# A change to a kernel

A Trainium2 kernel in raw Bass. Each change is traced through the code before it is run; then its result is given, and at the end why.

## The inputs

From the reference program:

~~~python
D_MODEL = 1024
BATCH = 1
SEQ = 512
DEPTH = 2
CHUNK = 64
Q_BLOCK = 128
ROPE_THETA = 10000.0
NORM_EPS = 1e-6
A_HEADS = 4
A_QK_DIM = 64
A_V_DIM = 2 * A_QK_DIM
B_HEADS = 8
B_Q_RANK = 256
B_KV_RANK = 128
B_NOPE_DIM = 64
B_ROPE_DIM = 32
B_V_DIM = 64
C_HEADS = 16
C_HEAD_DIM = 64
C_WIDTH = C_HEADS * C_HEAD_DIM
A_Q_COLS = A_HEADS * 2 * A_QK_DIM
A_V_COLS = A_HEADS * A_V_DIM
AB_IN_SPLITS = (A_Q_COLS, A_Q_COLS, A_V_COLS, B_Q_RANK, B_KV_RANK, B_ROPE_DIM)
AB_IN_DIM = sum(AB_IN_SPLITS)
AB_OUT_DIM = A_HEADS * A_V_DIM + B_HEADS * B_V_DIM
D_FF = ((8 * D_MODEL // 3 + 255) // 256) * 256
N_EVEN = (DEPTH + 1) // 2
N_ODD = DEPTH // 2
kernel_name = "hybrid_diff_mla_stickbreak_trunk"
_drawn_inputs = setup_inputs
def setup_inputs(seed: int = 0) -> dict:
    key = jax.random.key(seed)
    keys = list(jax.random.split(key, 32))
    def dense(shape, fan_in):
        return jax.random.normal(keys.pop(), shape, jnp.float32) * fan_in ** -0.5
    def gain(shape):
        return 1.0 + 0.02 * jax.random.normal(keys.pop(), shape, jnp.float32)
    return {
        "x": jax.random.normal(keys.pop(), (BATCH, SEQ, D_MODEL), jnp.float32),
        "norm_mix": gain((DEPTH, D_MODEL)),
        "norm_ffn": gain((DEPTH, D_MODEL)),
        "ab_w_in": dense((N_EVEN, D_MODEL, AB_IN_DIM), D_MODEL),
        "a_q_norm": gain((N_EVEN, A_QK_DIM)),
        "a_k_norm": gain((N_EVEN, A_QK_DIM)),
        "a_lambda": 0.1 * jax.random.normal(keys.pop(), (N_EVEN, 4, A_QK_DIM), jnp.float32),
        "a_out_norm": gain((N_EVEN, A_V_DIM)),
        "b_q_a_norm": gain((N_EVEN, B_Q_RANK)),
        "b_w_q_b": dense((N_EVEN, B_Q_RANK, B_HEADS * (B_NOPE_DIM + B_ROPE_DIM)), B_Q_RANK),
        "b_kv_a_norm": gain((N_EVEN, B_KV_RANK)),
        "b_w_kv_b": dense((N_EVEN, B_KV_RANK, B_HEADS * (B_NOPE_DIM + B_V_DIM)), B_KV_RANK),
        "b_q_nope_norm": gain((N_EVEN, B_NOPE_DIM)),
        "b_q_rope_norm": gain((N_EVEN, B_ROPE_DIM)),
        "b_k_nope_norm": gain((N_EVEN, B_NOPE_DIM)),
        "b_k_rope_norm": gain((N_EVEN, B_ROPE_DIM)),
        "ab_w_out": dense((N_EVEN, AB_OUT_DIM, D_MODEL), AB_OUT_DIM),
        "c_w_in": dense((N_ODD, D_MODEL, 3 * C_WIDTH), D_MODEL),
        "c_w_out": dense((N_ODD, C_WIDTH, D_MODEL), C_WIDTH),
        "ffn_w_gate": dense((DEPTH, D_MODEL, D_FF), D_MODEL),
        "ffn_w_up": dense((DEPTH, D_MODEL, D_FF), D_MODEL),
        "ffn_w_down": dense((DEPTH, D_FF, D_MODEL), D_FF),
    }
def setup_inputs(seed=0):
    import zlib
    import numpy as np
    out = dict(_drawn_inputs(seed))
    spreads = {}
    factors = {'norm_ffn': 3.15,
     'a_q_norm': 4.466,
     'a_k_norm': 5.018,
     'a_out_norm': 4.832,
     'b_q_a_norm': 8.0,
     'b_kv_a_norm': 8.0,
     'b_q_nope_norm': 8.0,
     'b_q_rope_norm': 8.0,
     'b_k_nope_norm': 8.0,
     'b_k_rope_norm': 8.0}
    for name, (base, spread) in spreads.items():
        noise = np.random.default_rng([zlib.crc32(name.encode()), seed]).standard_normal(out[name].shape)
        drawn = base * np.exp(spread * noise) if base else spread * noise
        out[name] = jnp.asarray(drawn.astype(out[name].dtype))
    for name, factor in factors.items():
        out[name] = (out[name] * factor).astype(out[name].dtype)
    return out
~~~

## The kernel

This version passes the check below. Parts that the changes do not touch are left out, as marked.

~~~python
import math
import numpy as np
import concourse.bass as bass
from concourse import mybir
F32 = mybir.dt.float32
F32R = mybir.dt.float32r
ALU = mybir.AluOpType
ACT = mybir.ActivationFunctionType
AX = mybir.AxisListType.X
P = 128
D = 1024
SEQ = 512
KT = D // P
NB = SEQ // P
# ... lines 15 to 19 left out
B_HEADS, B_NOPE, B_ROPE, B_V = 8, 64, 32, 64
B_QK = B_NOPE + B_ROPE
# ... lines 22 to 30 left out
LAT = B_QRANK + B_KVRANK + B_ROPE
# ... lines 32 to 51 left out
T_M = 0
T_Y = 48
T_A = 96
# ... lines 55 to 57 left out
Z_Q = 256
Z_K = 288
# ... lines 60 to 78 left out
Z_B = (Z_B0, Z_B1)
T_N = 544
def width_of(g):
    if g < G_PJ[0]:
        return 2 * LAT
    if G_B <= g < G_B + 4:
        return 4 * (B_NOPE + B_V) if (g - G_B) % 2 else 8 * B_QK
# ... lines 86 to 89 left out
def trunk(nc, xt, w_ab, w_in, w_down, mats, masks_a, masks_c, tabs, rows, vecs, out):
    cursor = [nc.sbuf_base]
    def place(name, shape, dt, at=None):
# ... lines 93 to 99 left out
    def pair(name, shape, at=None):
# ... lines 101 to 110 left out
    tiny, _ = place("tiny", [P, T_N], F32)
# ... lines 112 to 118 left out
    qb, _ = place("qb", [P, B_HEADS, NB, B_QK], F32)
    kb, _ = place("kb", [P, B_HEADS, NB, B_NOPE], F32)
# ... lines 121 to 130 left out
    tbq, _ = place("tbq", [P, NB, 2 * B_ROPE], F32)
    tbk, _ = place("tbk", [P, NB, 2 * B_ROPE], F32)
# ... lines 133 to 135 left out
    q0 = phase0 + 2 * half
    assert vb0 == phase0 + 2 * half + 4 * B_HEADS * NB * (B_QK + B_NOPE)
    latn, end = place("latn", [P, NB, LAT], F32, at=phase0 + half // 2)
    assert end <= phase0 + half - 4 * 2 * NB * B_ROPE
    t2b, _ = place("t2b", [P, 2 * NB * B_ROPE], F32, at=phase0 + half - 4 * 2 * NB * B_ROPE)
    lat_sq, end = place("lat_sq", [P, NB, LAT], F32, at=phase0 + half)
    bk_sq, end = place("bk_sq", [P, 2, 4 * B_NOPE], F32, at=phase0 + half + half // 2)
    pj_sq, end = place("pj_sq", [P, SEQ], F32, at=phase0 + 2 * half - 4 * SEQ)
    bq_sq, end = place("bq_sq", [P, 2, 4 * B_QK], F32, at=phase0 + half // 2)
    rawt, end = place("rawt", [P, NB * 2 * (A_DIM + B_ROPE)], F32, at=q0)
    rawg, end = place("rawg", [P, 4 * (A_DIM + B_ROPE)], F32, at=end)
    rawm, end = place("rawm", [P, 2, 256], F32, at=end)
    assert end <= q0 + 4 * B_HEADS * NB * B_QK
# ... lines 149 to 151 left out
    krs, end = place("krs", [P, NB, B_ROPE], F32, at=r0)
    krpad, end = place("krpad", [P, NB, B_QK], F32, at=end)
# ... lines 154 to 157 left out
    kb0 = q0 + 4 * B_HEADS * NB * B_QK
    vahi = [place(f"va{n}_hi", [P, NB, 2 * P], F32R, at=at)[0] for n, at in enumerate((q0, q0 + vsize))]
    valo = [place(f"va{n}_lo", [P, NB, 2 * P], F32R, at=at)[0] for n, at in enumerate((kb0, q0 + 2 * vsize))]
    (akhi, aklo), end = pair("ak", [P, SEQ], at=bq0)
    (aqhi, aqlo), end = pair("aq", [P, 2, SEQ], at=end)
    assert end <= bq0 + 4 * (4 * SEQ + 4 * NB * A_DIM + 4 * NB * B_ROPE)
# ... lines 164 to 197 left out
    def S(name):
        if name not in sems:
            sems[name] = nc.alloc_semaphore(name)
        return sems[name]
    def wait(eng, name, value):
        if not isinstance(value, int) or value > 0:
            eng.wait_ge(S(name), value)
    M = {n: mat[:, i, :] for i, n in enumerate(MATS)}
    def v(col, n=1, rows=P):
# ... lines 207 to 213 left out
    def at_norm(n, what, value):
        return S("norm_" + what), value + n * {"sq": KT, "hi": KT, "lo": KT, "sum": KT - 1}.get(what, 1)
# ... lines 216 to 219 left out
    def load_chunk(sp, g, s, src, width):
        wait(sp, "w_lo", g - (WSLOTS - 1))
        sp.dma_start(wraw[:, s, 0:width], src).then_inc(S(f"w_in{s}"), 16)
    def split_hi(act, g, s, use, width=W_IN):
        act.wait_ge(S(f"w_in{s}"), 16 * use)
        wait(act, "chunk_done", g - (WSLOTS - 1))
# ... lines 226 to 260 left out
    m_hi = [mhi[:, k, :] for k in range(KT)]
    m_lo = [mlo[:, k, :] for k in range(KT)]
    SUM = {n: i for i, n in enumerate(("x", "o0", "o1", "o2", "o3", "n1", "n2", "n3"))}
    ROOT = {n: i for i, n in enumerate(("lat", "b0", "b1", "q0", "k0", "k1", "q1", "o0", "o1", "o2", "o3", "n1", "n2",
                                        "n3"))}
    SPREAD = {n: i for i, n in enumerate(("o0", "o1", "o2", "o3", "n1", "n2", "n3"))}
    def rs_sum_pe(sources, cols, nh, b):
        for i in range(NB):
            for n, (src, rows) in enumerate(sources):
                last = nc.tensor.matmul(bank[b][:, i * nh:(i + 1) * nh], src[0:rows, i * P:(i + 1) * P],
                                        cols[0:rows, :], start=(n == 0), stop=(n == len(sources) - 1))
        last.then_inc(S("rs_sum"), 1)
    def rs_mean_dve(dve, name, scale, b):
        dve.wait_ge(S("rs_sum"), SUM[name] + 1)
        nc.vector.tensor_scalar(tiny[:, T_M:T_M + NB], bank[b][:, 0:NB], scale, EPS, ALU.mult,
                                ALU.add).then_inc(S("rs_mean"), 1)
    def rs_act(act, name, n):
        r = ROOT[name]
        m, y = tiny[:, T_M:T_M + n], tiny[:, T_Y:T_Y + n]
        act.wait_ge(S("rs_mean"), r + 1)
        nc.scalar.activation(y, m, ACT.Ln).then_inc(S("rs_ln"), 1)
        act.wait_ge(S("rs_ln"), r + 1)
        nc.scalar.activation(y, y, ACT.Exp, scale=-0.5).then_inc(S("rs_exp"), 1)
# ... lines 284 to 295 stand in the diff
            z = tiny[:, Z_O + i:Z_O + i + 1]
            last = nc.tensor.matmul(bank[b][:, i * P:(i + 1) * P], z.broadcast_to([P, P]), M["ident"], start=True,
                                    stop=True)
        last.then_inc(S("rs_spread"), 1)
    def norm_act(act, n, d):
        nc.scalar.activation(hhi[:, d, :], x[:, d, :], ACT.Copy,
                             scale=v(V_GAIN + KT * n + d)).then_inc(S("norm_hi"), 1)
        if d >= 2:
            act.wait_ge(*at_norm(n, "sum", max(1, d - 2)))
        nc.scalar.activation(sqn[:, d % 2, :], x[:, d, :], ACT.Square).then_inc(S("norm_sq"), 1)
    def norm_dve(dve, n, d):
        dve.wait_ge(*at_norm(n, "hi", d + 1))
        nc.vector.scalar_tensor_tensor(hlo[:, d, :], x[:, d, :], v(V_GAIN + KT * n + d), hhi[:, d, :],
                                       ALU.mult, ALU.subtract).then_inc(S("norm_lo"), 1)
    def norm_pool(pool, n, d):
        if d == 0:
            return
        pool.wait_ge(*at_norm(n, "sq", d + 1))
        if d > 1:
            pool.wait_ge(*at_norm(n, "sum", d - 1))
        nc.gpsimd.tensor_tensor(ssum[:], sqn[:, 0, :] if d == 1 else ssum[:], sqn[:, d % 2, :],
                                ALU.add).then_inc(S("norm_sum"), 1)
    def norm_sum_dve(dve, n, d):
# ... lines 319 to 323 left out
        nc.vector.tensor_tensor(ssum[:], sqn[:, 0, :] if d == 1 else ssum[:], sqn[:, d % 2, :],
                                ALU.add).then_inc(S("norm_sum"), 1)
# ... lines 326 to 328 left out
    def norm_rstd_dve(dve, n, b, meanwhile=None):
        rs_mean_dve(dve, f"n{n}", 1.0 / D, b)
        rs_newton_dve(dve, f"n{n}", NB, Z_O)
# ... lines 332 to 336 left out
    def need_h(pe, n):
        def first(kt):
            pe.wait_ge(*at_norm(n, "lo", kt + 1))
# ... lines 340 to 359 left out
    def out_dve(dve, g0, L, n):
        for d in range(KT):
            dve.wait_ge(S("chunk_done"), g0 + d + 1)
            nc.vector.tensor_tensor(x[:, d, :], bank[OUT_BANK[d % 2]][:], x[:, d, :],
                                    ALU.add).then_inc(S("out_x"), 1)
# ... lines 365 to 374 left out
    def ffn_pe(pe, L, n):
        g_first = (G_FFN0, G_FFN1)[L]
        for s in range(2):
            g0 = g_first + s * FFN_HALF
            def gate_up(f, j):
                for c in range(2):
# ... lines 381 to 385 left out
                    elif s:
# ... lines 387 to 420 left out
            def need_f(kt):
                pe.wait_ge(*at_net(L, "lo", s * HALF_F + kt + 1))
# ... lines 423 to 457 left out
    def ffn_dve(dve, L, n, n_next):
        g_first = (G_FFN0, G_FFN1)[L]
        norm_rstd_dve(dve, n, 7)
        for s in range(2):
# ... lines 462 to 475 left out
            for d in range(KT):
# ... lines 477 to 480 left out
                nc.vector.tensor_tensor(x[:, d, :], b[:], x[:, d, :], ALU.add).then_inc(S("net_x"), 1)
# ... lines 482 to 484 left out
    B_SCALE = B_QK ** -0.5
    LAT_AT = (0, B_QRANK, B_QRANK + B_KVRANK)
    LAT_N = (B_QRANK, B_KVRANK, B_ROPE)
# ... lines 488 to 491 left out
    def spread(ap, shape):
        return ap.broadcast_to(shape)
    def col(t, n=1):
        return tiny[:, t:t + n]
    def at_lat(i):
        return (S("lat"), i + 1) if i < NB - 1 else (S("chunk_done"), G_LAT + 4)
    def lat_pe(pe):
        for kt in range(KT):
            g, k = kt // 2, kt % 2
            c = slice(k * LAT, (k + 1) * LAT)
            pe.wait_ge(*at_norm(0, "lo", kt + 1))
# ... lines 503 to 529 left out
    def lat_mean_dve(dve):
        dve.wait_ge(S("rs_sum"), SUM["x"] + 1)
        nc.vector.tensor_scalar(col(T_M + 3 * NB, NB), bank[4][:, 0:NB], 1.0 / D, EPS, ALU.mult,
                                ALU.add).then_inc(S("l_eps"), 1)
        dve.wait_ge(S("l_eps"), 1)
        for t, scale in ((T_E, EPS), (T_EQ, EPS / A_SCALE ** 2)):
            nc.vector.tensor_scalar(col(t, NB), col(T_M + 3 * NB, NB), scale, None, ALU.mult).then_inc(S("l_eps"), 1)
        dve.wait_ge(S("l_eps"), 3)
        dve.wait_ge(S("l_sum"), NB)
        for j in range(3):
            last = nc.vector.scalar_tensor_tensor(col(T_M + j * NB, NB), col(T_LS + j * NB, NB), 1.0 / LAT_N[j],
                                                  col(T_E, NB), ALU.mult, ALU.add)
        last.then_inc(S("rs_mean"), 1)
    def lat_scale_dve(dve):
        for i in range(NB):
            if i == 0:
                dve.wait_ge(S("rs_root"), ROOT["lat"] + 1)
# ... lines 547 to 555 left out
    def lat_trans_pe(pe):
        for k in range(3):
            if k == 0:
                pe.wait_ge(S("l_q"), NB)
            elif k == 2:
# ... lines 561 to 573 left out
    def lat_lo_dve(dve, k):
        dve.wait_ge(S("l_hi"), k + 1)
        hi, lo = lat_parts(k)
        nc.vector.scalar_tensor_tensor(lo, bank[LAT_BANK[k]][:], v(LAT_V[k]), hi, ALU.mult,
                                       ALU.subtract).then_inc(S("l_lo"), 1)
    def rope_kr_dve(dve):
        dve.wait_ge(S("tabs"), 4)
        dve.wait_ge(S("l_kr"), NB)
        h = B_ROPE // 2
        t = t2b[:, 0:NB * B_ROPE].rearrange("p (i n) -> p i n", i=NB)
        o = krpad[:, :, B_NOPE:B_QK]
        nc.vector.memset(krpad[:, :, 0:B_NOPE], 0.0)
        nc.vector.tensor_tensor(t[:, :, 0:h], krs[:, :, h:B_ROPE], tbk[:, :, B_ROPE:B_ROPE + h],
                                ALU.mult).then_inc(S("kr_c"), 1)
        nc.vector.tensor_tensor(t[:, :, h:B_ROPE], krs[:, :, 0:h], tbk[:, :, B_ROPE + h:2 * B_ROPE],
                                ALU.mult).then_inc(S("kr_c"), 1)
        nc.vector.tensor_tensor(o, krs[:], tbk[:, :, 0:B_ROPE], ALU.mult).then_inc(S("kr_c"), 1)
        dve.wait_ge(S("kr_c"), 3)
        nc.vector.tensor_tensor(o, o, t, ALU.add).then_inc(S("kr"), 1)
    def kr_trans_pe(pe):
        pe.wait_ge(S("kr"), 1)
        pe.wait_ge(S("l_lo"), 1)
        for i in range(NB):
            last = nc.tensor.transpose(bank[LAT_BANK[0]][0:B_QK, i * P:(i + 1) * P], krpad[:, i, :], M["ident"])
        last.then_inc(S("kr_t"), 1)
    def kr_hi_act(act):
        act.wait_ge(S("kr_t"), 1)
        r = slice(B_NOPE, B_QK)
        nc.scalar.activation(bkhi[r, :], bank[LAT_BANK[0]][r, :], ACT.Copy).then_inc(S("kr_hi"), 1)
    def kr_lo_dve(dve):
        dve.wait_ge(S("kr_hi"), 1)
        r = slice(B_NOPE, B_QK)
        nc.vector.tensor_tensor(bklo[r, :], bank[LAT_BANK[0]][r, :], bkhi[r, :], ALU.subtract).then_inc(S("kr_lo"), 1)
    KV_BANK = (2, 3, 5)
    BQ_N, BKV_N = 4 * B_QK, 4 * (B_NOPE + B_V)
    def at_bq(hf, i):
        return (S("bq"), 3 * hf + i + 1) if i < NB - 1 else (S("chunk_done"), G_B + 2 * hf + 1)
    def at_bkv(hf, i):
        return (S("bkv"), 3 * hf + i + 1) if i < NB - 1 else (S("chunk_done"), G_B + 2 * hf + 2)
    def bq_pe(pe, hf, i):
        g, n = G_B + 2 * hf, NB * hf + i
# ... lines 615 to 626 left out
    def bkv_pe(pe, hf, i):
        g, n = G_B + 2 * hf + 1, NB * hf + i
# ... lines 629 to 638 left out
    def bq_act(act, hf, i):
        n = NB * hf + i
        act.wait_ge(*at_bq(hf, i))
# ... lines 642 to 645 left out
        nc.scalar.activation(qb[:, 4 * hf:4 * hf + 4, i, :], y, ACT.Copy).then_inc(S("bq_ev"), 1)
# ... lines 647 to 649 left out
    def bq_dve(dve, hf, i):
        dve.wait_ge(S("bq_sq"), NB * hf + i + 1)
        y = bq_sq[:, i % 2, :].rearrange("p (h n) -> p h n", h=4)
        nc.vector.reduce_sum(tiny[:, T_BS + 48 * hf + i:T_BS + 48 * hf + 16:NB], y[:, :, 0:B_NOPE], AX)
        nc.vector.reduce_sum(tiny[:, T_BS + 48 * hf + 32 + i:T_BS + 48 * hf + 48:NB], y[:, :, B_NOPE:B_QK], AX).then_inc(S("bq_sum"), 1)
    def bkv_act(act, hf, i):
        n = NB * hf + i
        act.wait_ge(*at_bkv(hf, i))
        c = slice(256 * hf, 256 * hf + 256)
        nc.scalar.activation(vbhi[:, i, c], bank[KV_BANK[n % 3]][:, 256:512], ACT.Copy)
        if n >= 2:
            act.wait_ge(S("bk_sum"), n - 1)
        nc.scalar.activation(bk_sq[:, i % 2, :], bank[KV_BANK[n % 3]][:, 0:256], ACT.Square).then_inc(S("bk_sq"), 1)
    def bkv_dve(dve, hf, i):
        n = NB * hf + i
        b = bank[KV_BANK[n % 3]]
        dve.wait_ge(S("bk_sq"), n + 1)
        nc.vector.tensor_copy(kb[:, 4 * hf:4 * hf + 4, i, :],
                              b[:, 0:256].rearrange("p (h n) -> p h n", h=4)).then_inc(S("bk_ev"), 1)
        c = slice(256 * hf, 256 * hf + 256)
        nc.vector.tensor_tensor(vblo[:, i, c], b[:, 256:512], vbhi[:, i, c], ALU.subtract).then_inc(S("bv_lo"), 1)
        nc.vector.reduce_sum(tiny[:, T_BS + 48 * hf + 16 + i:T_BS + 48 * hf + 32:NB], bk_sq[:, i % 2, :].rearrange("p (h n) -> p h n", h=4),
                             AX).then_inc(S("bk_sum"), 1)
# ... lines 673 to 712 stand in the diff
    def pj_of(i):
        return bank[PJ[i // 2]][:, 256 * (i % 2):256 * (i % 2) + 256]
    def pj_pe(pe, p, c, i):
        g = G_PJ[p] + c
        if i == 0:
            pe.wait_ge(S("w_lo"), g + 1)
        if c == 0 and p > 0 and i % 2 == 0:
            if p <= 4:
                pe.wait_ge(S("pj_c"), 2 * (p - 1) + i // 2 + 1)
            else:
                pe.wait_ge(S("va_lo"), NB * (p - 5) + i + 2)
        o = pj_of(i)
        for k in range(4):
            w = slice(256 * k, 256 * k + 256)
            nc.tensor.matmul(o, tok(hhi, 4 * c + k, i), whi[:, slot(g), w], start=(c == 0 and k == 0 and i % 2 == 0),
                             stop=False, skip_group_check=True)
            nc.tensor.matmul(o, tok(hlo, 4 * c + k, i), whi[:, slot(g), w], start=False, stop=False,
                             skip_group_check=True)
            last = nc.tensor.matmul(o, tok(hhi, 4 * c + k, i), wlo[:, slot(g), w], start=False,
                                    stop=(c == 1 and k == 3), skip_group_check=True)
        if i == NB - 1:
            last.then_inc(S("chunk_done"), 1)
        elif c == 1 and i == 1:
            last.then_inc(S("pj"), 1)
    def qk_act(act, p, t):
        n = 2 * p + t
        act.wait_ge(*at_pj(p, t))
        wait(act, "pj_sum", n)
# ... lines 741 to 743 left out
    def qk_dve(dve, p, t):
        dst, tab = qk_of(p)
        s = A_DIM // 2
        y = bank[PJ[t]][:].rearrange("p (i j n) -> p i j n", i=2, n=A_DIM)
        u = t2[:, 512 * t:512 * t + 512].rearrange("p (i j n) -> p i j n", i=2, n=A_DIM)
        o = dst[:, p % 2, 2 * t:2 * t + 2, :].rearrange("p i (j n) -> p i j n", n=A_DIM)
        def of(a, w):
            return spread(tab[:, 2 * t:2 * t + 2, a:a + w].rearrange("p i (j n) -> p i j n", j=1), [P, 2, 4, w])
        if t == 0:
            dve.wait_ge(S("tabs"), 4)
            wait(dve, "pj_add", p)
        dve.wait_ge(S("pj_sq"), 2 * p + t + 1)
        nc.vector.tensor_tensor(u[:, :, :, 0:s], y[:, :, :, s:2 * s], of(A_DIM, s), ALU.mult)
        nc.vector.tensor_tensor(u[:, :, :, s:2 * s], y[:, :, :, 0:s], of(A_DIM + s, s), ALU.mult)
        nc.vector.tensor_tensor(o, y, of(0, A_DIM), ALU.mult).then_inc(S("pj_c"), 1)
        nc.vector.reduce_sum(col(T_AS + 16 * p + 8 * t, 8), pj_sq[:].rearrange("p (j n) -> p j n", n=A_DIM),
                             AX).then_inc(S("pj_sum"), 1)
    def qk_add_pool(pool, p):
        pool.wait_ge(S("pj_c"), 2 * p + 2)
        dst, _ = qk_of(p)
        o = dst[:, p % 2, :, :].rearrange("p i n -> p (i n)")
        nc.gpsimd.tensor_tensor(o, o, t2[:], ALU.add).then_inc(S("pj_add"), 1)
    def k_scale_pool(pool, p):
        pool.wait_ge(S("pj_add"), p + 1)
        pool.wait_ge(S("rs_root"), ROOT[GROUPS[p]] + 1)
        o = ka[:, p - 2, :, :].rearrange("p i (j n) -> p (i j) n", n=A_DIM)
        z = col(Z_K + 16 * (p - 2), 16).rearrange("p (n o) -> p n o", o=1)
# ... lines 771 to 776 stand in the diff
                                       col(T_AS + 16 * p, 16).rearrange("p (i j) -> p i j", i=NB), 1.0 / n, e, ALU.mult,
                                       ALU.add).then_inc(S("rs_mean"), 1)
    def va_act(act, p, t):
        act.wait_ge(*at_pj(p, t))
        for i in (2 * t, 2 * t + 1):
            nc.scalar.activation(vahi[p - 4][:, i, :], pj_of(i), ACT.Copy,
                                 scale=col(Z_LAT + 3 * NB + i)).then_inc(S("va_hi"), 1)
    def va_dve(dve, p, t):
        dve.wait_ge(S("va_hi"), NB * (p - 4) + 2 * t + 2)
        for i in (2 * t, 2 * t + 1):
            nc.vector.scalar_tensor_tensor(valo[p - 4][:, i, :], pj_of(i), col(Z_LAT + 3 * NB + i),
                                           vahi[p - 4][:, i, :], ALU.mult, ALU.subtract).then_inc(S("va_lo"), 1)
    PO = (0, 256, 512, 896)
    PT_AT = ((0, 0, SEQ), (SEQ, P, SEQ), (SEQ + 384 + P, P, SEQ))
    V_AT = (0, SEQ, SEQ + 384 + 256, SEQ + 384)
    def p_of(t, b):
        return t[:, PO[b]:PO[b] + SW[b]]
    def pt_trans_pe(pe):
        for c, blocks in enumerate((((0, 0), (1, 0), (2, 0), (3, 0)), ((1, 1), (2, 1), (3, 1)), ((3, 3), (2, 2), (3, 2)))):
            for n, (b, kb) in enumerate(blocks):
                at = (4 - len(blocks) + n) * P
                last = nc.tensor.transpose(bank[c][:, at:at + P], pn[:, PO[b] + kb * P:PO[b] + (kb + 1) * P], M["ident"])
            last.then_inc(S("h_t"), 1)
    def pt_parts(t, c):
        at, lo, hi = PT_AT[c]
        return t[:, at:at + hi - lo], bank[c][:, lo:hi]
    def b_score_of(b):
        return (bank[0][:, 0:256], bank[0][:, 256:512], bank[1][:, 0:384], bank[2][:])[b]
    def b_scores_pe(pe, u):
# ... lines 806 to 811 left out
        for b in range(NB):
            o, w = b_score_of(b), SW[b]
            for n, (a, c) in enumerate(((bqhi, bkhi), (bqhi, bklo), (bqlo, bkhi))):
                nc.tensor.matmul(o, a[0:B_QK, b * P:(b + 1) * P], c[0:B_QK, 0:w], start=(n == 0), stop=False,
# ... lines 816 to 830 left out
    def b_inv_dve(dve, u, c):
        b, n = B_MAX[c]
        dve.wait_ge(S("h_e"), NB * u + b + n)
        nc.vector.reciprocal(col(T_R + b, n), col(T_L + b, n)).then_inc(S("h_r"), 1)
# ... lines 835 to 850 left out
    def b_values_pe(pe, u, kb):
        pe.wait_ge(S("h_plo"), 3 * u + min(kb + 1, 3))
        if kb == 0:
            wait(pe, "h_mlo", u)
# ... lines 855 to 869 left out
    def b_qk_pe(pe, u):
        pe.wait_ge(S("b_qk"), u // 2 + 1)
        pe.wait_ge(S("b_nope"), 2 * (u // 2) + 2)
# ... lines 873 to 876 left out
        for i in range(NB):
            last = nc.tensor.transpose(bank[TRQ][0:B_QK, i * P:(i + 1) * P], qb[:, u, i, :], M["ident"])
# ... lines 879 to 883 left out
        for i in range(NB):
            last = nc.tensor.transpose(bank[TRK][0:B_NOPE, i * P:(i + 1) * P], kb[:, u, i, :], M["ident"])
        last.then_inc(S("h_kt"), 1)
    def b_qk_act(act, u):
        act.wait_ge(S("h_qt"), u + 1)
        nc.scalar.activation(bqhi[0:B_QK, :], bank[TRQ][0:B_QK, :], ACT.Copy,
                             scale=tiny[0:B_QK, T_BQ:T_BQ + 1]).then_inc(S("h_qhi"), 1)
        act.wait_ge(S("h_kt"), u + 1)
        nc.scalar.activation(bkhi[0:B_NOPE, :], bank[TRK][0:B_NOPE, :], ACT.Copy,
                             scale=v(V_BK, rows=B_NOPE)).then_inc(S("h_khi"), 1)
    def b_qk_dve(dve, u):
        dve.wait_ge(S("h_qhi"), u + 1)
        nc.vector.scalar_tensor_tensor(bqlo[0:B_QK, :], bank[TRQ][0:B_QK, :], tiny[0:B_QK, T_BQ:T_BQ + 1], bqhi[0:B_QK, :],
                                       ALU.mult, ALU.subtract).then_inc(S("h_qlo"), 1)
        dve.wait_ge(S("h_khi"), u + 1)
        nc.vector.scalar_tensor_tensor(bklo[0:B_NOPE, :], bank[TRK][0:B_NOPE, :], v(V_BK, rows=B_NOPE),
                                       bkhi[0:B_NOPE, :], ALU.mult, ALU.subtract).then_inc(S("h_klo"), 1)
# ... lines 901 to 929 left out
    def zq(u, b, j=0, n=1):
        return col(Z_Q + 16 * (u // 2) + 4 * b + 2 * (u % 2) + j, n)
    def a_max_dve(dve, u, b):
# ... lines 933 to 942 left out
        if b == 0 and u % 2 == 0:
            dve.wait_ge(S("rs_root"), ROOT[GROUPS[u // 2]] + 1)
# ... lines 945 to 951 left out
    def a_probs_dve(dve, u, c):
# ... lines 953 to 960 left out
        for k in range(b, b + n):
            nc.vector.scalar_tensor_tensor(p_of(pn, k), p_of(e1, k), col(T_RHO + k), p_of(pn, k), ALU.mult,
                                           ALU.add).then_inc(S("h_p"), 1)
        if c == 2:
            l0 = tiny[:, T_L:T_L + 8:2]
            nc.vector.scalar_tensor_tensor(col(T_L0, NB), l0, EPS, l0, ALU.mult, ALU.mult).then_inc(S("a_l0"), 1)
# ... lines 967 to 977 left out
    def a_values_pe(pe, u, kb):
# ... lines 979 to 984 left out
        hi, lo = vahi[u // 2], valo[u // 2]
        c = slice(P * (u % 2), P * (u % 2) + P)
        for n, (a, t) in enumerate(((hi, pthi), (hi, ptlo), (lo, pthi))):
# ... lines 988 to 991 left out
    def a_qk_pe(pe, u):
# ... lines 993 to 996 left out
        else:
            pe.wait_ge(*at_a("qlo", 2 * u))
            pe.wait_ge(*at_a("klo", u))
            wait(pe, "a_on", u - 1)
# ... lines 1001 to 1013 left out
        nc.scalar.activation(akhi[:], bank[TRK][:], ACT.Copy).then_inc(S("h_khi"), 1)
    def a_qk_dve(dve, u):
        for j in range(2):
            dve.wait_ge(*at_a("qhi", 2 * u + j + 1))
            r = slice(64 * j, 64 * j + 64)
            nc.vector.tensor_tensor(aqlo[r, j, :], bank[TRQ][r, :], aqhi[r, j, :], ALU.subtract).then_inc(S("h_qlo"), 1)
        dve.wait_ge(*at_a("khi", u + 1))
        nc.vector.tensor_tensor(aklo[:], bank[TRK][:], akhi[:], ALU.subtract).then_inc(S("h_klo"), 1)
    def a_zero_dve(dve):
        dve.wait_ge(S("h_s"), 3 * B_HEADS)
        for t in (aqhi, aqlo):
            nc.vector.memset(t[64:128, 0, :].bitcast(F32), 0.0)
            nc.vector.memset(t[0:64, 1, :].bitcast(F32), 0.0)
    def a_osq_act(act, u):
        act.wait_ge(*at_a("o", u + 1))
        nc.scalar.activation(osq[:], bank[OUT][:], ACT.Square).then_inc(S("a_osq"), 1)
        if u:
            act.wait_ge(*at_a("mlo", u))
        nc.scalar.activation(on[:], bank[OUT][:], ACT.Copy, scale=col(T_OG)).then_inc(S("a_og"), 1)
    def a_osum_pe(pe, u):
        pe.wait_ge(S("a_osq"), u + 1)
        if u < A_HEADS - 1:
            pe.wait_ge(*at_a("klo", u + 2))
        rs_sum_pe([(osq, P)], M["ones"][:, 0:1], 1, TRK)
# ... lines 1038 to 1043 stand in the diff
        if u < A_HEADS - 1:
            pe.wait_ge(*at_a("qlo", 2 * u + 4))
        rs_spread_pe(pe, f"o{u}", TRQ)
    def a_on_dve(dve, u):
        dve.wait_ge(S("rs_spread"), SPREAD[f"o{u}"] + 1)
        dve.wait_ge(S("a_og"), u + 1)
        nc.vector.tensor_tensor(on[:], on[:], bank[TRQ][:], ALU.mult).then_inc(S("a_on"), 1)
    def a_mhi_act(act, u):
        act.wait_ge(S("a_on"), u + 1)
        nc.scalar.activation(mhi[:, u, :], on[:], ACT.Copy).then_inc(S("h_mhi"), 1)
    def a_mlo_dve(dve, u):
        dve.wait_ge(*at_a("mhi", u + 1))
        nc.vector.tensor_tensor(mlo[:, u, :], on[:], mhi[:, u, :], ALU.subtract).then_inc(S("h_mlo"), 1)
    def out_step_pe(g, e, b, k, first, start, stop):
        w = slice((4 * e + k) * P, (4 * e + k + 1) * P)
        nc.tensor.matmul(b, whi[:, slot(g), w], mhi[:, first + k, :], start=start, stop=False)
        nc.tensor.matmul(b, whi[:, slot(g), w], mlo[:, first + k, :], start=False, stop=False)
        return nc.tensor.matmul(b, wlo[:, slot(g), w], mhi[:, first + k, :], start=False, stop=stop)
    def ob_pe(pe, u, e):
        g = G_OB + u
        pe.wait_ge(S("w_lo"), g + 1)
        if u == 0 and e == 0:
            pe.wait_ge(S("h_mlo"), B_HEADS)
            pe.wait_ge(S("va_lo"), 2 * NB)
# ... lines 1068 to 1072 left out
    def ob_dve(dve, u, e):
# ... lines 1074 to 1078 left out
        nc.vector.tensor_tensor(x[:, d, :], bank[7][:], x[:, d, :], ALU.add).then_inc(S("ob_x"), 1)
    OA_BANK = (6, 7, 2, OUT)
    def oa_pe(pe, d, tiles):
        g, e, b = G_OA + d // 2, d % 2, bank[OA_BANK[d % 4]][:]
        if tiles[0] == 0:
# ... lines 1084 to 1086 left out
            elif d == 0:
                pe.wait_ge(*at_a("mlo", A_HEADS - 1))
            elif d == 1:
                pe.wait_ge(S("ob_x"), KT)
            elif d == 3:
# ... lines 1092 to 1098 left out
    def oa_dve(dve, d):
# ... lines 1100 to 1103 left out
        nc.vector.tensor_tensor(x[:, d, :], bank[OA_BANK[d % 4]][:], x[:, d, :], ALU.add).then_inc(S("out_x"), 1)
# ... lines 1105 to 1120 left out
    def c_proj_pe(pe, u, t, n=None):
        c = "qkv".index(t)
# ... lines 1123 to 1133 left out
        for kb in range(NB):
# ... lines 1135 to 1152 left out
    def c_chain_dve(dve, u, j, b):
# ... lines 1154 to 1157 left out
        nc.vector.scalar_tensor_tensor(cs[:, r], z, 0.0, ca[j][:, r], ALU.max, ALU.add).then_inc(S(f"c_sp{j}"), 1)
# ... lines 1159 to 1164 left out
        for kb in range(NB):
# ... lines 1166 to 1193 left out
        for kb in range(NB):
# ... lines 1195 to 1201 left out
    def c_y_dve(dve, u, t):
        c = "qkv".index(t)
# ... lines 1204 to 1245 left out
    def c_v_dve(dve, u):
        dve.wait_ge(S("c_vhi"), u + 1)
        src, hi, lo = c_v_parts()
        nc.vector.tensor_tensor(lo, src, hi, ALU.subtract).then_inc(S("c_vlo"), 1)
    with nc.Block() as block:
# ... lines 1251 to 1299 left out
        def _(pool):
# ... lines 1301 to 1303 left out
                    with pool.Fori(0, loops) as i:
                        for j in range(WSLOTS):
                            split_lo(pool, i * WSLOTS + (g0 + j), slot(g0 + j), width)
                else:
                    loops = 0
                for k in range(loops * WSLOTS, n):
                    split_lo(pool, g0 + k, slot(g0 + k), width)
            def lo(g):
                split_lo(pool, g, slot(g), width_of(g))
            def table(dst, at, gain_at, n):
                nc.gpsimd.tensor_tensor(dst[:], rawt[:, at:at + NB * n].rearrange("p (i n) -> p i n", i=NB),
                                        spread(rawg[:, gain_at:gain_at + n].rearrange("p (i n) -> p i n", i=1),
                                               [P, NB, n]), ALU.mult).then_inc(S("tabs"), 1)
            for g in range(5):
                lo(g)
            pool.wait_ge(S("tabs_in"), 16)
            pool.wait_ge(S("rows_in"), 16)
            table(tbk, NB * 2 * A_DIM, 4 * A_DIM + 2 * B_ROPE, 2 * B_ROPE)
            lo(5)
            table(tq, 0, 0, 2 * A_DIM)
            table(tk, 0, 2 * A_DIM, 2 * A_DIM)
            table(tbq, NB * 2 * A_DIM, 4 * A_DIM, 2 * B_ROPE)
            for g in range(6, 10):
# ... lines 1327 to 1339 stand in the diff
                    qk_add_pool(pool, 1 + u // 2)
                elif u in (3, 5):
                    k_scale_pool(pool, (u + 1) // 2)
            for u in range(A_HEADS):
                lo(22 + u)
            lo(26)
            for d in range(KT):
                norm_pool(pool, 1, d)
                if d % 2:
                    lo(G_OA + 3 + d // 2)
            for L, g_first in ((0, G_FFN0), (1, G_FFN1)):
                run(g_first + 3, 2 * HALF_F - 3, W_IN)
                run(g_first + 2 * HALF_F, KT, W_DOWN)
                run(g_first + FFN_HALF, 2 * HALF_F, W_IN)
                gd = g_first + FFN_HALF + 2 * HALF_F
                run(gd, 3, W_DOWN)
                for d in range(KT):
                    if L == 0:
                        norm_pool(pool, 2, d)
                    if gd + d + 3 < N_CHUNKS:
                        split_lo(pool, gd + d + 3, slot(gd + d + 3), width_of(gd + d + 3))
                if L == 0:
                    run(G_C + 3, 3 * C_PAIRS - 3, W_IN)
# ... lines 1363 to 1367 left out
        def _(act):
# ... lines 1369 to 1382 left out
            nc.scalar.activation(tiny[:, T_LE:T_LE + 2], bank[5][:, 0:2], ACT.Exp).then_inc(S("lam_exp"), 1)
# ... lines 1384 to 1400 left out
            rs_act(act, "b0", 48)
# ... lines 1402 to 1407 left out
            rs_act(act, "b1", 48)
# ... lines 1409 to 1413 left out
            for u in range(B_HEADS):
# ... lines 1415 to 1426 left out
                if u in (1, 3, 5):
                    rs_act(act, {1: "q0", 3: "k0", 5: "k1"}[u], 16)
# ... lines 1429 to 1435 left out
                if u == 6:
                    rs_act(act, "q1", 16)
# ... lines 1438 to 1522 left out
        def _(dve):
# ... lines 1524 to 1526 left out
            nc.vector.tensor_tensor(tiny[:, T_LP:T_LP + 1], v(V_LAM), v(V_LAM + 1), ALU.mult).then_inc(S("lam_prod"), 1)
            nc.vector.tensor_tensor(tiny[:, T_LP + 1:T_LP + 2], v(V_LAM + 2), v(V_LAM + 3),
                                    ALU.mult).then_inc(S("lam_prod"), 1)
            nc.vector.tensor_scalar(tiny[:, T_OG:T_OG + 1], v(V_AO), 1.0 - LAM0, None,
                                    ALU.mult)
            nc.vector.tensor_scalar(tiny[:, T_BQ:T_BQ + 1], v(V_BQ), B_SCALE, None, ALU.mult)
# ... lines 1533 to 1539 left out
            lat_mean_dve(dve)
            rs_newton_dve(dve, "lat", 16, Z_LAT)
            lat_scale_dve(dve)
            dve.wait_ge(S("lam_exp"), 1)
            nc.vector.tensor_tensor(tiny[:, T_LD:T_LD + 1], tiny[:, T_LE + 1:T_LE + 2], tiny[:, T_LE:T_LE + 1],
                                    ALU.subtract).then_inc(S("lam"), 1)
            dve.wait_ge(S("lam"), 1)
            nc.vector.tensor_scalar(tiny[:, T_NLAM:T_NLAM + 1], tiny[:, T_LD:T_LD + 1], -LAM0, None,
                                    ALU.add).then_inc(S("lam"), 1)
            dve.wait_ge(S("lam"), 2)
            dve.wait_ge(S("masks_in"), 16)
            nc.vector.tensor_copy(cmask[:], rawm[:]).then_inc(S("cmask"), 1)
            lat_lo_dve(dve, 0)
            lat_lo_dve(dve, 1)
            rope_kr_dve(dve)
            lat_lo_dve(dve, 2)
            for t in range(2):
                qk_dve(dve, 0, t)
            for i in range(NB):
                bq_dve(dve, 0, i)
            for i in range(NB):
                bkv_dve(dve, 0, i)
            b_mean_dve(dve, 0)
# ... lines 1563 to 1578 stand in the diff
            for u in range(B_HEADS):
                b_max_dve(dve, u, 0)
                if u:
                    b_out_dve(dve, u - 1)
                b_max_dve(dve, u, 1)
                b_max_dve(dve, u, 2)
                if u in (1, 3, 5):
# ... lines 1586 to 1612 stand in the diff
                    va_dve(dve, 2 + u // 2, 0)
            for u in range(A_HEADS):
                a_max_dve(dve, u, 0)
                if u == 0:
                    b_out_dve(dve, B_HEADS - 1)
                a_max_dve(dve, u, 1)
                if u:
                    a_omean_dve(dve, u - 1)
                if u == 0:
                    va_dve(dve, 5, 1)
                a_max_dve(dve, u, 2)
                if u:
                    rs_newton_dve(dve, f"o{u - 1}", NB, Z_O)
                a_max_dve(dve, u, 3)
                a_probs_dve(dve, u, 0)
                a_probs_dve(dve, u, 1)
                if u:
                    a_on_dve(dve, u - 1)
                a_probs_dve(dve, u, 2)
                if u:
                    a_mlo_dve(dve, u - 1)
                ob_dve(dve, u, 0)
                if u < A_HEADS - 1:
# ... lines 1636 to 1641 left out
            rs_newton_dve(dve, f"o{u}", NB, Z_O)
# ... lines 1643 to 1653 left out
            def c_out(u, j):
                dve.wait_ge(S("c_lower"), u * 2 + (j + 1))
                r = slice(C_DIM * j, C_DIM * (j + 1))
                nc.vector.tensor_tensor(co[r, :], bank[CO][0:C_DIM, :], co[r, :], ALU.add).then_inc(S("c_out"), 1)
# ... lines 1658 to 1694 left out
                    c_out_lo(u, 0)
                if nxt is None:
                    c_out(u, 1)
                    c_out_lo(u, 1)
            c_dve(None, 0)
            c_dve(0, 1)
            with dve.Fori(1, C_PAIRS - 1) as i:
                c_dve(i, i + 1)
            c_dve(C_PAIRS - 1, None)
            out_dve(dve, G_OUT1, 1, 3)
            ffn_dve(dve, 1, 3, None)
        @block.tensor
        def _(pe):
            def keep_busy(n):
                for _ in range(n):
                    nc.tensor.matmul(bank[7][:], zeros[:, 0:P], zeros[:, 0:SEQ], start=True, stop=True)
            pe.wait_ge(S("zeros"), 1)
            keep_busy(10)
            lat_pe(pe)
            pe.wait_ge(S("mat_in"), 16)
            pe.wait_ge(S("lam_prod"), 2)
            nc.tensor.matmul(bank[5][:, 0:2], M["ones"], tiny[:, T_LP:T_LP + 2], start=True,
                             stop=True).then_inc(S("lam_sum"), 1)
# ... lines 1718 to 1726 stand in the diff
            kr_trans_pe(pe)
            for i in range(NB):
                bkv_pe(pe, 0, i)
            for i in range(NB):
                bq_pe(pe, 1, i)
            for i in range(NB):
                bkv_pe(pe, 1, i)
            for i in range(NB):
                pj_pe(pe, 1, 0, i)
            b_qk_pe(pe, 0)
            for i in range(NB):
                pj_pe(pe, 1, 1, i)
            for u in range(B_HEADS):
                p, c = 2 + u // 2, u % 2
                b_scores_pe(pe, u)
                if u < B_HEADS - 1:
                    b_qk_pe(pe, u + 1)
                else:
                    a_qk_pe(pe, 0)
                pj_pe(pe, p, c, 0)
                pj_pe(pe, p, c, 1)
                pj_pe(pe, p, c, 2)
                b_ptrans_pe(pe, u)
                pj_pe(pe, p, c, 3)
# ... lines 1751 to 1820 left out
def constants():
# ... lines 1822 to 1840 left out
    tabs = np.concatenate([table(A_DIM // 2), table(B_ROPE // 2)], axis=1)
    return mats, masks_a, masks_c, tabs
def layout(i):
# ... lines 1844 to 1857 left out
    wkv = a["b_w_kv_b"][0].reshape(B_KVRANK, B_HEADS, B_NOPE + B_V)
    b = []
    for hf in range(2):
        h = slice(4 * hf, 4 * hf + 4)
        b.append(tokens(wq[:, hf * 4 * B_QK:(hf + 1) * 4 * B_QK], 2))
        b.append(np.concatenate([wkv[:, h, 0:B_NOPE].reshape(1, P, -1), wkv[:, h, B_NOPE:].reshape(1, P, -1)], axis=2))
# ... lines 1864 to 1886 left out
    gains_row = np.broadcast_to(np.concatenate(grow)[None, :], (P, 4 * (A_DIM + B_ROPE)))
# ... lines 1888 to 1893 left out
    vecs[:B_NOPE, V_BQ], vecs[B_NOPE:B_QK, V_BQ] = a["b_q_nope_norm"][0], 1.0
    vecs[:B_NOPE, V_BK] = a["b_k_nope_norm"][0]
# ... lines 1896 to 1912 left out
~~~

## The check

Each version is built for the chip and then run in the instruction-level simulator with its race detector on. The run must end, and the outputs must be finite and agree with the reference within bounds. A version can fail by a data race, a semaphore race, a deadlock, NaN or inf, wrong values, a read of memory that it has not written, or a refusal by the build. The simulator fills memory that was never written with NaN and refuses most reads of bytes that still belong to an earlier tile. The race detector takes semaphore waits and drains, with what follows from them, as order. Queue order serves between TensorE's matmuls and transposes, except in the row-tile case below; on another engine it does not order a compute instruction's write after an earlier compute instruction's read, whatever the distance. It also counts as data races, when nothing orders them, two engines on one PSUM bank and 32-partition quadrant, reads included; two matmuls from different row tiles of one tiling mode into one bank and quadrant; and two Pool instructions in which different Q7 cores both read or both write the same 16 partitions, the cores being counted from each operand's start partition. A wait on an engine's compute instruction covers its earlier compute instructions. Most reads of SBUF or PSUM bytes last written under another tensor's name are refused, padding included.

## Change 1, to the kernel above

~~~diff
--- before.py
+++ after.py
@@ -284,12 +284,27 @@
     def rs_newton_dve(dve, name, n, at):
         r = ROOT[name]
         m, y, a = (tiny[:, t:t + n] for t in (T_M, T_Y, T_A))
+        n_before = 2 * (r if r < ROOT["b0"] else r - len(POOL_ROOTS))
         dve.wait_ge(S("rs_exp"), r + 1)
+        wait(dve, "rs_root", r)
         nc.vector.scalar_tensor_tensor(a, m, -0.5, y, ALU.mult, ALU.mult).then_inc(S("rs_step"), 1)
-        dve.wait_ge(S("rs_step"), 2 * r + 1)
+        dve.wait_ge(S("rs_step"), n_before + 1)
         nc.vector.tensor_tensor(a, a, y, ALU.mult).then_inc(S("rs_step"), 1)
-        dve.wait_ge(S("rs_step"), 2 * r + 2)
+        dve.wait_ge(S("rs_step"), n_before + 2)
         nc.vector.scalar_tensor_tensor(tiny[:, at:at + n], a, 1.5, y, ALU.add, ALU.mult).then_inc(S("rs_root"), 1)
+    POOL_ROOTS = ("b0", "b1", "q0", "k0", "k1", "q1")
+    def rs_newton_pool(pool, name, n, at):
+        r, i = ROOT[name], 3 * POOL_ROOTS.index(name)
+        m, y, a = (tiny[:, t:t + n] for t in (T_M, T_Y, T_A))
+        pool.wait_ge(S("rs_exp"), r + 1)
+        pool.wait_ge(S("rs_root"), r)
+        nc.gpsimd.tensor_tensor(a, m, y, ALU.mult).then_inc(S("rs_pool"), 1)
+        pool.wait_ge(S("rs_pool"), i + 1)
+        nc.gpsimd.tensor_tensor(a, a, y, ALU.mult).then_inc(S("rs_pool"), 1)
+        pool.wait_ge(S("rs_pool"), i + 2)
+        nc.gpsimd.tensor_scalar(a, a, -0.5, 1.5, ALU.mult, ALU.add).then_inc(S("rs_pool"), 1)
+        pool.wait_ge(S("rs_pool"), i + 3)
+        nc.gpsimd.tensor_tensor(tiny[:, at:at + n], a, y, ALU.mult).then_inc(S("rs_root"), 1)
     def rs_spread_pe(pe, name, b):
         pe.wait_ge(S("rs_root"), ROOT[name] + 1)
         for i in range(NB):
@@ -673,40 +688,37 @@
     def b_mean_dve(dve, hf):
         dve.wait_ge(S("bq_sum"), NB * hf + NB)
         dve.wait_ge(S("bk_sum"), NB * hf + NB)
+        dve.wait_ge(S("rs_root"), ROOT[f"b{hf}"])
         nc.vector.scalar_tensor_tensor(col(T_M, 32), col(T_BS + 48 * hf, 32), 1.0 / B_NOPE, spread(col(T_EPS), [P, 32]),
                                        ALU.mult, ALU.add)
         nc.vector.scalar_tensor_tensor(col(T_M + 32, 16), col(T_BS + 48 * hf + 32, 16), 1.0 / B_ROPE,
                                        spread(col(T_EPS), [P, 16]), ALU.mult, ALU.add).then_inc(S("rs_mean"), 1)
-    def b_pair_dve(dve, pr):
+    def b_pair_pool(pool, pr):
         hf, h, z = pr // 2, 2 * pr, Z_B[pr // 2] + 8 * (pr % 2)
-        dve.wait_ge(S("rs_root"), ROOT[f"b{hf}"] + 1)
-        dve.wait_ge(S("bq_ev"), NB * hf + NB)
+        pool.wait_ge(S("rs_root"), ROOT[f"b{hf}"] + 1)
+        pool.wait_ge(S("bq_ev"), NB * hf + NB)
+        pool.wait_ge(S("bk_ev"), NB * hf + NB)
+        wait(pool, "b_rope", 4 * pr)
         q = qb[:, h:h + 2, :, :]
         s, c = B_ROPE // 2, B_NOPE
         t = t2b[:].rearrange("p (h i n) -> p h i n", h=2, i=NB)
         def tab(a, n):
             return spread(tbq[:, :, a:a + n].rearrange("p (o i) n -> p o i n", o=1), [P, 2, NB, n])
         def root(at, n):
-            return spread(col(z + at, 8).rearrange("p (h i o) -> p h i o", h=2, o=1), [P, 2, NB, n])
-        nc.vector.tensor_tensor(t[:, :, :, 0:s], q[:, :, :, c + s:B_QK], tab(B_ROPE, s), ALU.mult).then_inc(S("b_rope"), 1)
-        nc.vector.tensor_tensor(t[:, :, :, s:B_ROPE], q[:, :, :, c:c + s], tab(B_ROPE + s, s),
+            return spread(col(z + at, 8).rearrange("p (j o) -> p j o", o=1), [P, 8, n])
+        def flat(t, a, b):
+            return t[:, h:h + 2, :, a:b].rearrange("p h i n -> p (h i) n")
+        nc.gpsimd.tensor_tensor(t[:, :, :, 0:s], q[:, :, :, c + s:B_QK], tab(B_ROPE, s), ALU.mult).then_inc(S("b_rope"), 1)
+        nc.gpsimd.tensor_tensor(t[:, :, :, s:B_ROPE], q[:, :, :, c:c + s], tab(B_ROPE + s, s),
                                 ALU.mult).then_inc(S("b_rope"), 1)
-        dve.wait_ge(S("b_rope"), 4 * pr + 2)
-        nc.vector.tensor_tensor(q[:, :, :, c:B_QK], q[:, :, :, c:B_QK], tab(0, B_ROPE), ALU.mult).then_inc(S("b_rope"), 1)
-        dve.wait_ge(S("b_rope"), 4 * pr + 3)
-        nc.vector.tensor_tensor(q[:, :, :, c:B_QK], q[:, :, :, c:B_QK], t, ALU.add).then_inc(S("b_rope"), 1)
-        dve.wait_ge(S("b_rope"), 4 * pr + 4)
-        nc.vector.tensor_tensor(q[:, :, :, c:B_QK], q[:, :, :, c:B_QK], root(32, B_ROPE),
-                                ALU.mult).then_inc(S("b_qk"), 1)
-    def b_pair_pool(pool, pr):
-        hf, h, z = pr // 2, 2 * pr, Z_B[pr // 2] + 8 * (pr % 2)
-        pool.wait_ge(S("rs_root"), ROOT[f"b{hf}"] + 1)
-        pool.wait_ge(S("bq_ev"), NB * hf + NB)
-        pool.wait_ge(S("bk_ev"), NB * hf + NB)
-        for t, at in ((qb, 0), (kb, 16)):
-            o = t[:, h:h + 2, :, 0:B_NOPE].rearrange("p h i n -> p (h i) n")
-            nc.gpsimd.tensor_tensor(o, o, spread(col(z + at, 8).rearrange("p (j o) -> p j o", o=1), [P, 8, B_NOPE]),
-                                    ALU.mult).then_inc(S("b_nope"), 1)
+        pool.wait_ge(S("b_rope"), 4 * pr + 2)
+        nc.gpsimd.tensor_tensor(q[:, :, :, c:B_QK], q[:, :, :, c:B_QK], tab(0, B_ROPE), ALU.mult).then_inc(S("b_rope"), 1)
+        pool.wait_ge(S("b_rope"), 4 * pr + 3)
+        nc.gpsimd.tensor_tensor(q[:, :, :, c:B_QK], q[:, :, :, c:B_QK], t, ALU.add).then_inc(S("b_rope"), 1)
+        pool.wait_ge(S("b_rope"), 4 * pr + 4)
+        nc.gpsimd.tensor_tensor(flat(qb, c, B_QK), flat(qb, c, B_QK), root(32, B_ROPE), ALU.mult).then_inc(S("b_qk"), 1)
+        nc.gpsimd.tensor_tensor(flat(qb, 0, c), flat(qb, 0, c), root(0, c), ALU.mult).then_inc(S("b_nope"), 1)
+        nc.gpsimd.tensor_tensor(flat(kb, 0, c), flat(kb, 0, c), root(16, c), ALU.mult).then_inc(S("b_nope"), 1)
     GROUPS = ("q0", "q1", "k0", "k1", "v0", "v1")
     def at_pj(p, t):
         return (S("pj"), p + 1) if t == 0 else (S("chunk_done"), G_PJ[p] + 2)
@@ -771,6 +783,7 @@
         nc.gpsimd.tensor_tensor(o, o, spread(z, [P, 16, A_DIM]), ALU.mult).then_inc(S("pj_k"), 1)
     def qk_mean_dve(dve, p):
         dve.wait_ge(S("pj_sum"), 2 * p + 2)
+        dve.wait_ge(S("rs_root"), ROOT[GROUPS[p]])
         e, n = ((T_EQ, A_DIM * A_SCALE ** 2), (T_E, A_DIM))[p // 2]
         e = spread(col(e, NB).rearrange("p (i o) -> p i o", o=1), [P, NB, 4])
         nc.vector.scalar_tensor_tensor(col(T_M, 16).rearrange("p (i j) -> p i j", i=NB),
@@ -1038,6 +1051,7 @@
     def a_omean_dve(dve, u):
         dve.wait_ge(S("rs_sum"), SUM[f"o{u}"] + 1)
         dve.wait_ge(S("a_l0"), u + 1)
+        dve.wait_ge(S("rs_root"), ROOT[f"o{u}"])
         nc.vector.scalar_tensor_tensor(col(T_M, NB), bank[TRK][:, 0:NB], 1.0 / (2 * A_DIM), col(T_L0, NB), ALU.mult,
                                        ALU.add).then_inc(S("rs_mean"), 1)
     def a_ospread_pe(pe, u):
@@ -1327,13 +1341,22 @@
                 lo(g)
             qk_add_pool(pool, 0)
             lo(10)
+            rs_newton_pool(pool, "b0", 48, Z_B[0])
             b_pair_pool(pool, 0)
-            for g in range(11, 14):
-                lo(g)
+            lo(11)
+            rs_newton_pool(pool, "b1", 48, Z_B[1])
+            lo(12)
+            lo(13)
             for u in range(B_HEADS):
-                lo(14 + u)
                 if u % 2 == 0 and u < 6:
                     b_pair_pool(pool, u // 2 + 1)
+                lo(14 + u)
+                if u == 1:
+                    rs_newton_pool(pool, "q0", 16, Z_Q)
+                elif u in (3, 5):
+                    rs_newton_pool(pool, ("k0", "k1")[u // 4], 16, Z_K + 16 * (u // 4))
+                elif u == 7:
+                    rs_newton_pool(pool, "q1", 16, Z_Q + 16)
                 if u == 0:
                     qk_add_pool(pool, 1)
                 elif u in (2, 4):
@@ -1563,16 +1586,13 @@
             for i in range(2):
                 bq_dve(dve, 1, i)
             kr_lo_dve(dve)
-            rs_newton_dve(dve, "b0", 48, Z_B[0])
             for i in range(2, NB):
                 bq_dve(dve, 1, i)
             for i in range(NB):
                 bkv_dve(dve, 1, i)
             b_mean_dve(dve, 1)
-            b_pair_dve(dve, 0)
             nc.vector.memset(pthi[:, SEQ + 384:SEQ + 384 + P].bitcast(F32), 0.0)
             nc.vector.memset(ptlo[:, SEQ + 384:SEQ + 384 + P].bitcast(F32), 0.0)
-            rs_newton_dve(dve, "b1", 48, Z_B[1])
             b_qk_dve(dve, 0)
             for t in range(2):
                 qk_dve(dve, 1, t)
@@ -1586,27 +1606,21 @@
                     qk_mean_dve(dve, {1: 0, 3: 2, 5: 3}[u])
                 if u == B_HEADS - 1:
                     a_zero_dve(dve)
-                for c in range(3):
-                    b_inv_dve(dve, u, c)
+                b_inv_dve(dve, u, 0)
                 if u in (2, 4):
                     qk_dve(dve, 1 + u // 2, 1)
                 if u == 6:
                     va_dve(dve, 4, 1)
+                for c in range(1, 3):
+                    b_inv_dve(dve, u, c)
                 if u < B_HEADS - 1:
                     b_qk_dve(dve, u + 1)
                 else:
                     a_qk_dve(dve, 0)
                 for c in range(3):
                     b_pt_dve(dve, u, c)
-                if u == 1:
-                    rs_newton_dve(dve, "q0", 16, Z_Q)
-                elif u in (3, 5):
-                    rs_newton_dve(dve, ("k0", "k1")[u // 4], 16, Z_K + 16 * (u // 4))
-                elif u == 6:
+                if u == 6:
                     qk_mean_dve(dve, 1)
-                    rs_newton_dve(dve, "q1", 16, Z_Q + 16)
-                if u % 2 == 0 and u < 6:
-                    b_pair_dve(dve, u // 2 + 1)
                 if u in (1, 3):
                     qk_dve(dve, 2 + u // 2, 0)
                 if u in (5, 7):
@@ -1718,9 +1732,11 @@
             norm_pe(pe, 0, 4)
             for i in range(NB):
                 pj_pe(pe, 0, 0, i)
+            for i in range(2):
+                pj_pe(pe, 0, 1, i)
             pe.wait_ge(S("lam_exp"), 1)
             lat_trans_pe(pe)
-            for i in range(NB):
+            for i in range(2, NB):
                 pj_pe(pe, 0, 1, i)
             for i in range(NB):
                 bq_pe(pe, 0, i)
~~~

### Trace

**Step 1. Hunks in order.**
- `rs_newton_dve`: adds `wait(dve, "rs_root", r)` and counts `rs_step` from `n_before`. New `rs_newton_pool` uses `rs_pool`, `rs_root` and the `tiny` columns T_M, T_Y, T_A and Z.
- `b_mean_dve` gains an `rs_root` wait. `b_pair_dve` is gone and its rope work on `qb`, `t2b` and `tbq` moves into `b_pair_pool`.
- `qk_mean_dve` and `a_omean_dve` gain `rs_root` waits.
- Pool body: six Newton steps are added, and the `lo` and pair calls are reordered.
- DVE body: Newtons b0, b1, q0, k0, k1, q1 and the pairs are removed. `qk_dve(...,1)` and `va_dve(4,1)` move between `b_inv_dve(u,0)` and the other two.
- PE body: `pj_pe(0,1,0..1)` moves before `lat_trans_pe`.

**Step 2. Semaphore counts.** ROOT gives lat 0, b0 1, b1 2, q0 3, k0 4, k1 5, q1 6, o0 7 to o3 10, n1 11, n2 12, n3 13. On DVE, `n_before` is 0 for lat, 2*(7-6)=2 for o0, and 14 for n3. DVE now runs eight Newtons with two `rs_step` increments each, so the starts 0, 2, ..., 14 match. On Pool, `i` is 0, 3, ..., 15, and the issue order b0, b1, q0 (u=1), k0 (u=3), k1 (u=5), q1 (u=7) is the order of `POOL_ROOTS`.

**Step 3. Can two engines' `rs_root` increments meet one wait?** Pool waits `rs_root >= r` before it makes r+1. DVE waits r too, so o0 waits 7. All increments form one chain, and value r+1 always means root r.

**Step 4. Are T_M, T_Y and T_A safe between engines?** Before the change, DVE order protected T_M. Now `b_mean_dve(1)` waits for 2, meaning b0's root is done. `qk_mean_dve` waits 3 for p=0, 4 for p=2, 5 for p=3 and 6 for p=1, and `a_omean_dve(0)` waits 7. ACT overwrites T_Y only after `rs_mean`, which follows those waits. T_A is written by Pool after `rs_root >= r`, so lat's final DVE read is finished. Within Pool, each step waits for the previous one through `rs_pool`, as the Trainium skill's "GPSIMD Engine Reference" warns that consecutive Pool instructions are no barrier. `rs_mean_dve` for n1 has no new wait, but its predecessor o3 ran on DVE after `rs_root` 10, with o3's first step awaited by `rs_step`.

**Step 5. Is the arithmetic the same?** Pool computes m·y, ·y, then -0.5·a+1.5, then ·y, which is y(1.5-0.5·m·y²). The old form is the same Newton step up to rounding. All operands are SBUF fp32, and no PSUM operand reaches Pool.

**Step 6. Rope on Pool.** `t` has shape [P,2,4,32], and each q slice is partition plus three free dims, which is what DVE used. `flat` merges h (stride 384) with i (stride 96), and 4·96=384, so the merge is valid. `root` gives [P,8,n], with column j=4h+i as in the old `(h i o)` view. For pr=0 the waits are b_rope 2, 3 and 4, for pr=3 they are 14, 15 and 16. Each read after write and each in-place overwrite has its wait. The rope and nope slices are disjoint columns.

**Step 7. Who orders `t2b` for pair 0?** `wait(pool, "b_rope", 0)` emits nothing, and `rope_kr_dve` wrote and read `t2b` on DVE. Pool waits `rs_root >= 2`, which follows `rs_exp` 2, which follows `rs_mean` 2 from `b_mean_dve(0)`. That instruction stands after `rope_kr_dve` in DVE's code, and a wait covers earlier instructions of the engine. The `kr` add is therefore finished. Later pairs wait for b_rope 4·pr, the add that reads `t`.

**Step 8. Does Pool read `tbq` after its own write without a wait?** `table(tbq...)` is the fourth `tabs` increment. Pool does not wait on it directly, but `rope_kr_dve` has `dve.wait_ge(S("tabs"), 4)`, and the chain of step 7 passes through DVE after it. That orders the read.

**Step 9. `qb` and its aliases.** `bq_ev` orders ACT's writes. `vahi[0]` covers `qb` bytes 0 to 4095, heads 0 to 2. `valo[1]` starts at 8192 and covers heads 5 to 7. Those writes come after PE transposed the heads, and `b_qk_pe` waits on both `b_qk` and `b_nope`. `b_nope` 2·pr+2 is the last Pool instruction of the pair, so Pool's accesses are covered as well.

**Step 10. Waits lost with the removed DVE blocks.** DVE loses the `rs_exp` 2 wait ahead of the `pthi` memset, but `rs_root` 2 in `b_mean_dve(1)` implies it and stands before the memset. It also loses `rs_exp` 3 before `b_qk_dve(0)`, which has its own `h_qhi` wait. `qk_mean_dve(0)` then waits `rs_root` 3. The readers of Z wait for themselves: `k_scale_pool(2)` for 5, `a_max_dve(0)` for 4 and `a_max_dve(2)` for 7.

**Step 11. Deadlock through Pool's queue?**
- Newton b0 needs b_mean(0), hence PE chunks 6 and 7, whose `lo` is already issued. Pair 0 comes before `lo(11)`, and PE reaches `b_qk_pe(0)` before `pj_pe(1,1,...)`.
- Newton b1 needs b_mean(1), which uses chunks 8 and 9 and root 2. Both precede it.
- u=0: pair 1 needs root b0 only. PE's `b_qk_pe(2)` at u=1 gets it.
- u=1: Newton q0 needs `qk_mean_dve(0)`, at DVE u=1. It comes after `lo(15)`, so PE has chunks through 15.
- u=2: pair 2 feeds `b_qk_pe(4)` at PE u=3. `qk_add_pool(2)` needs `qk_dve(2,1)` at DVE u=2.
- u=3: k0 needs DVE u=3. Then u=4 gives pair 3 for `b_qk_pe(6)` at PE u=5.
- u=7: q1 needs `qk_mean_dve(1)` at DVE u=6, which waits root 6 from Pool's u=5. DVE first needs q1 at `a_max_dve(2)`.
No cycle shows.

**Step 12. DVE reorder.** At u=2, `qk_dve(2,1)` waits `pj_sq` 6, from `qk_act(2,1)`, whose chunk finished on PE at u=1. DVE now blocks there before `b_inv_dve(2,1)`. If ACT consumed `h_r` of c=1 before that `qk_act`, the two would lock. The ACT lines 1415 to 1426 and the `h_r` consumer are left out, so this stays open. On the PE side the earlier place helps: `pj_pe(3,0,2)` waits pj_c 6, and at u=6 `pj_pe(5,0,2)` waits va_lo 4.

**Step 13. PE reorder.** `pj_pe(0,1,0)` waits `w_lo` 6, from `lo(5)`, which Pool issues after `lo(0)` to `lo(4)`, the `tbk` table and its DMA waits. `lo(5)` presumably needs ACT's `split_hi(5)`. If that stood behind ACT's evacuation of `lat_trans_pe`, PE would hang. Lines 1384 to 1400 are left out, so this also stays open. Both PJ banks already held open groups across `lat_trans_pe`, so no new bank sharing arises. `pj` now reaches 1 before the transposes, which could let ACT write `pj_sq` early. `pj_sq` sits in the last 2048 bytes below phase0+2·half, while `latn` ends below phase0+half, so they do not overlap. DVE reaches `qk_dve(0,...)` only after `lat_lo_dve(dve, 2)`.

**Step 14. Weighing.** No printed line shows a certain fault. The riskiest new access is Pool's write to `t2b` and read of `tbq` in pair 0, closed by `pool.wait_ge(S("rs_root"), ROOT[f"b{hf}"] + 1)` through b_mean(0) and the `tabs` wait. What remains is a possible hang through ACT's unseen order (steps 12 and 13), ranked first among the failures. The forecast is a pass.

Verdict before the run: it passes the check (chance of passing: 80 in 100).

### Result

The version passed the check. It also gave the right result on a Trainium2 chip.

## Why change 1 passed

A near version failed with a data race:

~~~text
RaceCondition: Single-core race (core 0)
WRITE(tiny_57) without proper synchronization with prior op READ(tiny_57) which is Pool instruction #86, but this WRITE is only synchronized with Pool instructions through #84.
Prior Instruction I-804 :  PL TensorTensor wait:S[rs_root]>=6 out=[dt.float32@tiny_57_set+96:[[544, 128], [1, 16]]] in=[dt.float32@tiny_57_set:[[544, 128], [1, 16]], dt.float32@tiny_57_set+48:[[544, 128], [1, 16]]] op=AluOpType.mult  update:S[rs_pool]++1
[cut]
~~~

From that version to this one:

~~~diff
--- before.py
+++ after.py
@@ -1052,4 +1052,5 @@
         dve.wait_ge(S("rs_sum"), SUM[f"o{u}"] + 1)
         dve.wait_ge(S("a_l0"), u + 1)
+        dve.wait_ge(S("rs_root"), ROOT[f"o{u}"])
         nc.vector.scalar_tensor_tensor(col(T_M, NB), bank[TRK][:, 0:NB], 1.0 / (2 * A_DIM), col(T_L0, NB), ALU.mult,
                                        ALU.add).then_inc(S("rs_mean"), 1)
~~~

The change splits one chain of roots between Pool and DVE, while both still use the scratch columns T_M, T_Y and T_A of `tiny`. The easiest place to break is the hand-back after "q1", Pool's last root.

`rs_newton_pool` waits `rs_root` >= 6 and reads `m` and `y` in its first `tensor_tensor`. Later `a_omean_dve(dve, 0)` writes `col(T_M, NB)`. Its other waits, `rs_sum` and `a_l0`, need not follow that Pool read. The added `dve.wait_ge(S("rs_root"), ROOT[f"o{u}"])` waits for 7, the increment of q1's final Pool step, and a wait covers that engine's earlier instructions.

The near version differs by that line alone. Its message names the Pool read with `rs_root>=6`, inputs at offsets 0 and 48 and output at 96, 16 columns each: this is q1's first step. The writer is not printed; it is likely `a_omean_dve(dve, 0)`, ordered only through Pool #84, two short of #86. The wait inside `rs_newton_dve` comes too late, after the write.

In the earlier kernel DVE ran the q1 Newton itself, and its `rs_step` waits covered the read of T_M. The rule, that a compute instruction's write needs a wait or an explicit drain covering an earlier compute instruction's read, comes from the check and the message.

The trace in hindsight. The forecast was right. Step 4 decided it: it lists "`a_omean_dve(0)` waits 7" among the guards of T_M. Its remark that before the change "DVE order protected T_M" is loose: queue order on DVE does not order a write after an earlier read, and the `rs_step` waits gave that order. Step 14 instead named the `t2b` and `tbq` accesses of pair 0 as riskiest; the near run points to T_M.

Step 11 is false in "DVE first needs q1 at `a_max_dve(2)`". The first DVE wait for `rs_root` 7 is in `a_omean_dve(dve, 0)`, called at u=1 of the `A_HEADS` loop, before `a_max_dve` with u=2.

Steps 12 and 13 stayed open on left-out ACT lines. The pass shows that neither possible hang occurs in this version. The other recounted values hold: eight DVE Newtons, `n_before` 0 to 14, and Pool's `i` 0 to 15.

To carry over. When part of a chain that shares scratch columns moves to another engine, check at each hand-back that the first write of every shared column, which may stand in a helper before the chain's own wait, waits for the other engine's last read.
